# A change to a kernel

A Trainium2 kernel in Tile. Each change is traced through the code before it is run; then its result is given, and at the end why.

## The inputs

From the reference program:

~~~python
D_MODEL = 1024
BATCH = 1
SEQ = 1024
DEPTH = 1
DEC_BATCH = 8
DEC_SEQ = 8
PAST_LEN = 8192
PAGE_SIZE = 128
EPS = 1e-6
POOL_WINDOWS = (2, 4, 8, 16)
N_POOL_GROUPS = len(POOL_WINDOWS)
D_POOL = D_MODEL // 2
POOL_GROUP = D_POOL // N_POOL_GROUPS
POOL_BUF = max(POOL_WINDOWS) - 1
SSM_EXPAND = 2
D_INNER = SSM_EXPAND * D_MODEL
HEAD_DIM = 64
N_HEADS = D_INNER // HEAD_DIM
N_BC_GROUPS = 4
HEADS_PER_GROUP = N_HEADS // N_BC_GROUPS
D_STATE = 128
CONV_W = 4
D_XBC = D_INNER + 2 * N_BC_GROUPS * D_STATE
CHUNK = 128
N_BRANCH = 2
SPLITS = (D_POOL, 2 * D_POOL, 2 * D_POOL + D_INNER, 2 * D_POOL + D_INNER + D_XBC,
          2 * D_POOL + D_INNER + D_XBC + N_HEADS)
IN_COLS = 2 * D_POOL + D_INNER + D_XBC + N_HEADS + N_BRANCH * D_MODEL
kernel_name = "pool_ssd_gated_hybrid_step"
_drawn_inputs = setup_inputs
def setup_inputs(seed: int = 0) -> dict:
    key = jax.random.key(seed)
    ks = jax.random.split(key, 24)
    nrm = lambda k, shape, s: jax.random.normal(k, shape, jnp.float32) * s
    dt0 = jnp.exp(jax.random.uniform(ks[13], (DEPTH, N_HEADS), jnp.float32, np.log(1e-3), np.log(1e-1)))
    return {
        "x_prompt": nrm(ks[0], (BATCH, SEQ, D_MODEL), 1.0),
        "x_sample": nrm(ks[1], (DEC_BATCH, DEC_SEQ, D_MODEL), 1.0),
        "state_pool": nrm(ks[2], (DEPTH, DEC_BATCH, POOL_BUF, D_POOL), 1.0),
        "state_conv": nrm(ks[3], (DEPTH, DEC_BATCH, CONV_W - 1, D_XBC), 1.0),
        "state_ssm": nrm(ks[4], (DEPTH, DEC_BATCH, N_HEADS, HEAD_DIM, D_STATE), 0.5),
        "c_prompt": nrm(ks[5], (BATCH, D_MODEL), 1.0),
        "c_sample": nrm(ks[6], (DEC_BATCH, D_MODEL), 1.0),
        "w_ada": nrm(ks[7], (DEPTH, D_MODEL, 3 * D_MODEL), 0.5 * D_MODEL ** -0.5),
        "b_ada": nrm(ks[8], (DEPTH, 3 * D_MODEL), 0.02),
        "norm_g": 1.0 + nrm(ks[9], (DEPTH, D_MODEL), 0.05),
        "w_in": nrm(ks[10], (DEPTH, D_MODEL, IN_COLS), D_MODEL ** -0.5),
        "conv_w": nrm(ks[11], (DEPTH, CONV_W, D_XBC), CONV_W ** -0.5),
        "conv_b": nrm(ks[12], (DEPTH, D_XBC), 0.02),
        "dt_bias": dt0 + jnp.log(-jnp.expm1(-dt0)),
        "a_log": jnp.log(jax.random.uniform(ks[14], (DEPTH, N_HEADS), jnp.float32, 1.0, 16.0)),
        "d_skip": 1.0 + nrm(ks[15], (DEPTH, N_HEADS), 0.1),
        "ssm_norm_g": 1.0 + nrm(ks[16], (DEPTH, D_INNER), 0.05),
        "pool_w": nrm(ks[17], (DEPTH, N_POOL_GROUPS, POOL_GROUP, POOL_GROUP), POOL_GROUP ** -0.5),
        "pool_scale": 1.0 + nrm(ks[18], (DEPTH, D_POOL), 0.1),
        "w_pool_out": nrm(ks[19], (DEPTH, D_POOL, D_MODEL), D_POOL ** -0.5),
        "w_ssm_out": nrm(ks[20], (DEPTH, D_INNER, D_MODEL), D_INNER ** -0.5),
        "w_o": nrm(ks[21], (DEPTH, D_MODEL, D_MODEL), D_MODEL ** -0.5),
        "final_g": 1.0 + nrm(ks[22], (D_MODEL,), 0.05),
    }
def setup_inputs(seed=0):
    import zlib
    import numpy as np
    out = dict(_drawn_inputs(seed))
    spreads = {}
    factors = {'d_skip': 8.0, 'ssm_norm_g': 7.011, 'pool_scale': 5.987}
    for name, (base, spread) in spreads.items():
        noise = np.random.default_rng([zlib.crc32(name.encode()), seed]).standard_normal(out[name].shape)
        drawn = base * np.exp(spread * noise) if base else spread * noise
        out[name] = __import__('jax').numpy.asarray(drawn.astype(out[name].dtype))
    for name, factor in factors.items():
        out[name] = (out[name] * factor).astype(out[name].dtype)
    return out
~~~

## The kernel

This version passes the check below. Parts that the changes do not touch are left out, as marked.

~~~python
from contextlib import ExitStack
import concourse.bass as bass
import concourse.tile as tile
from concourse import mybir
from concourse.masks import make_identity
from concourse._compat import with_exitstack
F32 = mybir.dt.float32
F32R = mybir.dt.float32r
AF = mybir.ActivationFunctionType
ALU = mybir.AluOpType
PSUM = bass.MemoryType.PSUM
DRAM = bass.MemoryType.DRAM
# ... lines 13 to 17 left out
P = 128
# ... lines 19 to 21 left out
NB = 8
NS = 64
T = SEQ + NS
DI = 2048
NH = 32
# ... lines 27 to 30 left out
NC = SEQ // CH
# ... lines 32 to 40 left out
def tile_pool_ssd_step(
    ctx: ExitStack, tc: tile.TileContext,
    x_prompt, x_sample, state_pool, state_conv, state_ssm, c, vecs, late, w_ada, b_ada, w_gate, w_in, w_dt,
    a_log, pool_w, w_pool_out, w_ssm_out, w_o, final_g,
    y_prompt, y_sample, new_pool_p, new_conv, new_ssm_p, new_pool_s, new_ssm_s,
):
    nc = tc.nc
    uid = [0]
    def nm(s):
        uid[0] += 1
        return f"{s}_{uid[0]}"
# ... lines 52 to 59 left out
    def open_(name, bufs, side="left"):
# ... lines 61 to 63 left out
    def close(n=1):
        for _ in range(n):
            kept.pop().__exit__(None, None, None)
# ... lines 67 to 69 left out
    right = tc.tile_pool(name="tf", bufs=1, side="right", reuse_waits="tile")
# ... lines 71 to 77 left out
    def PB():
        return psB.tile([P, 512], F32, tag="ps", name=nm("ps"))
    def PA():
        return psA.tile([P, 512], F32, tag="mm", name=nm("mm"))
# ... lines 82 to 85 left out
    load = nc.sync.dma_start
    store_ = nc.scalar.dma_start
    mm = nc.tensor.matmul
    act = nc.scalar.activation
    V = nc.vector
    ones = const([P, P], "ones")
    nc.gpsimd.memset(ones, 1.0)
    ident = const([P, P], "ident")
    make_identity(nc, ident)
# ... lines 95 to 104 left out
    store_(c9, c)
# ... lines 106 to 122 left out
    def tiles_of(c):
        return w_in[(c if c < C_DT else c - NH) // P]
# ... lines 125 to 155 left out
    def h_tile(k, j):
        if not hb:
            hb.extend(Y4(hp) for _ in range(2))
# ... lines 159 to 169 left out
    def gemm(w, rh, rl, nk, done, blocks=GB):
        for _ in gemm_(w, rh, rl, nk, done, blocks):
            pass
    def gemm_(w, rh, rl, nk, done, blocks=GB):
        for o, n in blocks:
            ps = PA()
            terms = [(h, r, k) for h, r in ((0, rh), (1, rh), (0, rl)) for k in range(nk)]
            for j, (h, r, k) in enumerate(terms):
                mm(ps[:, :n], w[k // 4][h][:, k % 4, :], r[k][:, o:o + n], start=(j == 0), stop=(j == len(terms) - 1))
# ... lines 179 to 190 left out
    acs_d, acS_d, E_d, dts_d = dram("acs_d", [NC, NH, P]), dram("acS_d", [NB, NH, 8]), dram("E_d", [NH, NS]), dram("dts_d", [P, T])
# ... lines 192 to 201 left out
    def behind(engine, n=0):
        of = (i for i in reversed(nc.cur_bb.bb.instructions) if i.engine == engine)
        for _ in range(n):
            next(of)
        return tc.issue_after(next(of))
    def splits():
# ... lines 208 to 213 left out
        def begin(n):
            raws[n] = gas[0].tile([P, 4, P], F32, tag="pw", name=nm("pw"), bufs=2)
            with tc.issue_after(paced()):
                store_(raws[n], jobs[n][0])
        def halve(n):
            raw, gain = raws[n], jobs[n][1]
            hi = gas[0].tile([P, 4, P], F32R, tag="ph", name=nm("ph"), bufs=1)
            with tc.issue_after(paced()):
# ... lines 222 to 225 left out
                store_(jobs[n][2][:, 0], hi.bitcast(F32))
            nc.gpsimd.tensor_tensor(raw.bitcast(F32R), raw, hi.bitcast(F32), ALU.subtract)
        def end(n):
            with tc.issue_after(paced()):
                store_(jobs[n][2][:, 1], raws.pop(n))
        at = {}
# ... lines 232 to 250 left out
    def a_part(i, j):
        sl = lambda s: slice(HF * i + SB * s, HF * i + SB * s + SB)
# ... lines 253 to 255 left out
    def s4_part(k, s):
        sl = slice(HF + SB * s, HF + SB * s + SB)
        return hh_[k][:, sl], hl_[k][:, sl]
    highs = []
    def pair_w(c0, c1, pri, second, apart=False):
        def run():
            with tc.high_priority(pri):
                cols = []
                for c in (c0, c1):
# ... lines 265 to 324 left out
    turn, banks_ = [0], [(PB, PA)]
    def product(w, A, use):
        for s in range(2):
            turn[0] += 1
            p = banks_[0][turn[0] % len(banks_[0])]()[:, :SB]
            for j in range(12):
                k = j % 4
                mm(p, w[j // 8][:, k], A(k, s)[j // 4 == 1], start=(j == 0), stop=(j == 11))
            with tc.high_priority(PRI):
                use(s, p)
    def strassen(w, d0, d1, second=False):
        def tmp(tag):
            return pa.tile([P, 2, SB], F32, tag=tag, name=nm(tag))
# ... lines 338 to 345 left out
        def fourth(s, p):
            out(d1, HF, u3, s1 if second else c2)(s, p)
            add(u2, u2)(s, p)
        s1, u2, u3, c2 = tmp("s1"), tmp("u2"), tmp("u3"), tmp("c2")
        product(w[0], a_part(0, 0), lambda s, p: act(s1[:, s], p, AF.Copy))
        yield
        w = list(w)
        b21 = w.pop(1 if second else 4)
        if second:
            product(b21, a_part(0, 1), out(d0, 0, s1, c2))
            yield
        product(w[1], s_part(S2), add(s1, u2))
# ... lines 358 to 362 left out
        if not second:
            product(b21, a_part(0, 1), out(d0, 0, s1, s1))
# ... lines 365 to 368 left out
    def pair(c0, c1, f0, f1, pri=PRI, second=True, apart=False):
        def run(w):
            w, prep = w
            prep_q.remove(prep)
            for _ in prep:
                pass
            its = [f0, f1]
            for n, _ in enumerate(strassen(w, *[next(it) for it in its], second=second)):
# ... lines 377 to 383 left out
        get_w = pair_w(c0, c1, pri, second, apart)
# ... lines 385 to 391 left out
    def step():
        while later:
            if next(later[0], later) is not later:
                return
            later.pop(0)
# ... lines 397 to 404 left out
    def to_dram(func, dst):
        yield
        def done(o, n, comb, buf):
# ... lines 408 to 410 left out
            if s:
                store_(dst[:, o + n - HF:o + n], buf.rearrange("p s n -> p (s n)"))
        yield done
    def dt_w():
        raw = tfp.tile([P, KT, NH], F32, tag="dtw", name="dtw", bufs=1)
# ... lines 416 to 424 left out
    def u_unit(gi):
# ... lines 426 to 443 left out
        store_(new_pool_s[gi], stp)
        u15 = sm.tile([P, 27], F32, tag="t27", name=nm("u15"))
        act(u15[:, 0:15], up[:, SEQ:SEQ + 15], AF.Copy)
        store_(new_pool_p[gi], u15[:, 0:15])
        yield
        a, av = up, us
        ab = [GA([P, T]) for _ in range(2)]
# ... lines 451 to 471 left out
        for o, n in BLK:
            ps = PB()
            mm(ps[:, :n], pwt, d[:, o:o + n], start=True, stop=True)
# ... lines 475 to 477 left out
    def zp_unit(gi):
# ... lines 479 to 486 left out
        store_(yp_d[:, gi], sz)
# ... lines 488 to 495 left out
    ORDER1 = """
# ... lines 497 to 502 left out
        h1.0 out2.6 ada1.0 h0.0 lo1.0.V warm4 t0.0.A out1.4 h0.1 out2.0 ada1.2 t0.1.A l0.0.V warm1 ta2.0.A
        pr0.0 l0.1.V out2.5 t1.0.A pr0.1 t2.0 ta2.1.A out1.1 ada1.4 h2.0 l1.0.V ada1.6 h1.1 t2.1 l2.0.V
        pr1.0 mr1 h2.1 t1.1.A l2.1.G pr2.0 l1.1.V end1 pr2.1 md1 ta2.3.V h1.2 pr1.1 h0.3 t1.2.V t0.3.A t2.3
        ada2.0 l1.2.V h0.2 ada2.2 h2.3 t0.2.V ada2.4 hi0.1 l0.3.V l2.3.V ada2.6 h1.3 l0.2.V hi1.1 pr1.2
        t1.3.V mr2 lo1.1.V ta2.2.A end2 l1.3.G pr0.2 md2 pr0.3 t2.2 ta2.4.A lo0.1.V pr1.3 h1.4 t2.4 h0.5
        t1.4.V h2.2 ada3.0 t0.5.V h2.4 ada3.2 l2.2.V h1.5 ada3.4 l2.4.G h0.4 ada3.6 t1.5.A l0.5.V pr2.2 mr3
        dwd ta2.5.A l1.5.V t0.4.V end3 t2.5 pr2.3 l0.4.V h2.5 l1.4.G md3 pr0.4 h0.7 l2.5.V wh0 pr0.5 t0.7.V
        h0.6 wl0.V pr1.4 h1.6 tc.V h1.7 ca1.V m0.0 t0.6.A ca0.V s1h1 cb0.V s1h0 pr1.5 u0.0 cc0.V wh1 m0.1
# ... lines 511 to 519 left out
    def first():
# ... lines 521 to 525 left out
        def bank(key):
            p = free.pop(0)
            held[key] = (PA() if p == "A" else PB(), p)
            return held[key][0]
        def give(key):
            t, p = held.pop(key)
# ... lines 532 to 537 left out
        tiles = tuple(tuple(range(a, b)) for a, b in zip((0,) + XG, XG))
# ... lines 539 to 549 left out
        def unit(g, e):
# ... lines 551 to 554 left out
            for i in tiles[g]:
                n = xr[i][1]
                d = dg[0][:, i * P:i * P + n]
                if e == "V":
                    V.tensor_scalar(d, ident[:, :n], rs[:, i:i + 1], None, ALU.mult)
                else:
                    act(d, ident[:, :n], AF.Copy, scale=rs[:, i:i + 1])
        def spread(g):
            pr, c = bank(("spread", g)), 0
            for i in tiles[g]:
                n = xr[i][1]
                mm(pr[:, c:c + n], ones, dg[0][:, i * P:i * P + n], start=True, stop=True)
# ... lines 567 to 574 left out
        def turn(g, k):
# ... lines 576 to 578 left out
            for i in tiles[g]:
                nc.tensor.transpose(px[:, c:c + P], xr[i][0][:, k * P:(k + 1) * P], ident)
# ... lines 581 to 591 left out
        def warm(n):
# ... lines 593 to 599 left out
            for _ in range(n):
                mm(t[:, 256:256 + P], ones, ones, start=True, stop=True)
        mr_ = {}
        def ada(p, k0):
# ... lines 604 to 606 left out
            for k in (k0, k0 + 1):
                for j in range(4):
                    mm(pm[p][32 * j:32 * j + 32, :n], scT[:, k, :], wraw[p, k][:, j // 2, j % 2 * n:j % 2 * n + n],
# ... lines 610 to 613 left out
        def end(p):
            nc.tensor.transpose(bank(("end", p))[:, :P], mr_[p], ident)
        def md_(p):
            a, b = PARTS[p]
            pv = give(("end", p))[:, :P].rearrange("p (j b) -> p j b", j=4)
            for s in (1, 0):
                m = slice(8 * s + a, 8 * s + b)
                V.tensor_tensor(md[:, m], pv[:, 2 * s:2 * s + 2, 0:9],
                                vT[:, m].unsqueeze(2).to_broadcast([P, 2, 9]), ALU.add)
                if s:
                    V.tensor_tensor(md[:, m], md[:, m],
                                    vT[:, 16 + a:16 + b].unsqueeze(2).to_broadcast([P, 2, 9]), ALU.mult)
# ... lines 626 to 636 left out
        def scaled(b, k, eg):
            o, _, e = ends(b)
# ... lines 639 to 644 left out
        def t_(b, k, eg="V"):
# ... lines 646 to 649 left out
            V.tensor_tensor(ts_, ts_, md[:, 8 + k, 1:9].unsqueeze(2).to_broadcast([P, NB, 8]), ALU.mult)
            V.tensor_tensor(ts_, ts_, md[:, k, 1:9].unsqueeze(2).to_broadcast([P, NB, 8]), ALU.add)
# ... lines 652 to 666 left out
        def pr(b, k):
# ... lines 668 to 671 left out
            for j, (s, r) in enumerate(((0, hh_), (1, hh_), (0, hl_))):
                for t in range(2):
                    mm(held["pr", b, t][0][:, :n], w[t, k // 4][s][:, k % 4, :], r[k][:, o:o + n],
                       start=(j == k == 0), stop=(j == 2 and k == KT - 1))
        wide = []
        def sg(b, t):
# ... lines 678 to 685 left out
            store_(gs_d[t][:, o:o + n], buf[:, :n])
        def dwd():
            dtw.append(tfp.tile([P, 4, NH], F32, tag="dwd", name="dwd", bufs=1))
            minus(dtw[1], dtw[0][:, 4:8], dtw[0][:, 0:4], "V")
        def dt_mm(key, s, terms):
            ps = bank(("dt", key, s))
            for j, (ws, x, h) in enumerate(terms):
                for r in range(4):
                    c = h + s * SB
                    mm(ps[32 * r:32 * r + 32, :SB], ws(r), tf[r + x][:, c:c + SB], start=(j == 0), stop=(j == len(terms) - 1))
# ... lines 696 to 707 left out
        def dt_store(h):
            store_(dts_d[:, h:h + HF], tf[0][:, h:h + HF])
        def gt(k0):
            if k0 == 0:
                gp2.append(PC())
            for k in (k0, k0 + 1):
                for j in range(4):
                    mm(gp2[0][32 * j:32 * j + 32, :256], scT[:, k, :], gw[k][:, 256 * j:256 * j + 256],
# ... lines 716 to 720 left out
        L_, R_ = slice(0, HF), slice(HF, T)
# ... lines 722 to 739 left out
        source = {"s2": (S2, lambda k: tf[k][:, L_]), "s3": (S3, lambda k: tf[k][:, R_]), "s1": (S1, lambda k: tf[k + 4][:, R_])}
# ... lines 741 to 751 left out
        cols, diffs, sums = {}, {}, {}
# ... lines 753 to 775 left out
        def m(i, s):
            p = bank(("m", i, s))[:, :SB]
            for j in range(12):
                k = j % 4
                mm(p, w[i][j // 8][:, k], AS[i](k, s)[j // 4 == 1], start=(j == 0), stop=(j == 11))
        def tmp(tag):
            if tag not in sums:
                sums[tag] = pa.tile([P, 2, SB], F32, tag=tag, name=nm(tag))
            return sums[tag]
        def z(tag, s, half, d):
            b = sums[tag]
            act(b[:, s], b[:, s], AF.Silu)
            if s:
                store_(z_d[0][:, d, HF * half:HF * half + HF], b.rearrange("p s n -> p (s n)"))
        def u(i, s):
            p = give(("m", i, s))[:, :SB]
            if i in (0, 2):
                act(tmp(("s1", 0, "u3")[i])[:, s], p, AF.Copy)
            elif i == 1:
                V.tensor_tensor(tmp("c2")[:, s], sums["s1"][:, s], p, ALU.add)
            elif i == 3:
                V.tensor_tensor(tmp("u2")[:, s], sums["s1"][:, s], p, ALU.add)
            elif i == 4:
                V.tensor_tensor(sums["s1"][:, s], sums["u2"][:, s], p, ALU.add)
            elif i == 5:
                V.tensor_tensor(sums["c2"][:, s], sums["s1"][:, s], p, ALU.add)
                V.tensor_tensor(sums["u2"][:, s], sums["u2"][:, s], p, ALU.add)
                V.tensor_tensor(sums["u3"][:, s], sums["s1"][:, s], sums["u3"][:, s], ALU.subtract)
# ... lines 804 to 843 left out
        def loads():
            while waiting and said.issuperset(waiting[0][0]):
                waiting.pop(0)[1]()
# ... lines 847 to 851 left out
        calls.update(tb=t2, tc=t3)
# ... lines 853 to 869 left out
        in_line(every)
    def conv_unit(mc, g, row):
        stc = sm.tile([P, 24], F32, tag="stc", name=nm("stc"), bufs=4)
        load(stc, state_conv[mc])
        yield
        rp = GA([P, CW_])
        seg = rp[:, SEQ + 3:CW_].rearrange("p (b t) -> p b t", t=11)
        V.memset(rp[:, 0:3], 0.0)
        act(seg[:, :, 0:3], stc.rearrange("p (b t) -> p b t", t=3), AF.Copy)
        def done(o, n, comb, buf):
            e = min(o + n, SEQ) - o
            comb(rp[:, 3 + o:3 + o + e], 0, e)
            if e < n:
                comb(seg[:, :, 3:11], e, n, lambda t: t.rearrange("p (b t) -> p b t", t=8))
        yield done
        t27 = sm.tile([P, 27], F32, tag="t27", name=nm("t27"))
        act(t27[:, 0:24].rearrange("p (s t) -> p s t", t=3),
            rp[:, SEQ:SEQ + 88].rearrange("p (s t) -> p s t", t=11)[:, :, 0:3], AF.Copy)
        act(t27[:, 24:27], rp[:, SEQ + 88:SEQ + 91], AF.Copy)
        n = CW_ - 3
        d = GA([P, CW_])
        act(d[:, :n], rp[:, 0:n], AF.Identity, scale=cvT[:, mc:mc + 1], bias=cvT[:, 96 + mc:97 + mc])
        yield
        for k in range(1, 4):
            V.scalar_tensor_tensor(d[:, :n], rp[:, k:k + n], cvT[:, 24 * k + mc:24 * k + mc + 1], d[:, :n],
                                   ALU.mult, ALU.add)
            if k < 3:
                yield 1
        s64 = sm.tile([P, NB, 8], F32, tag="rsm", name=nm("s64"))
        act(d[:, :SEQ], d[:, :SEQ], AF.Silu)
        act(s64, d[:, SEQ + 3:CW_].rearrange("p (b t) -> p b t", t=11)[:, :, 0:8], AF.Silu)
        store_(xbc_d[g][:, :, row].rearrange("c p t -> p c t"), d[:, :SEQ].rearrange("p (c t) -> p c t", t=P))
# ... lines 902 to 908 stand in the diff
        nc.gpsimd.memset(maskS, 1.0)
        nc.gpsimd.affine_select(maskS, maskS, [[8, NB], [1, 8]], ALU.is_ge, 0.0, base=0, channel_multiplier=-1)
        nc.gpsimd.affine_select(maskS, maskS, [[-8, NB], [0, 8]], ALU.is_ge, 0.0, base=0, channel_multiplier=1)
        nc.gpsimd.tensor_copy(blkS.rearrange("p (b i) -> p b i", i=8), blk.unsqueeze(2).to_broadcast([NS, NB, 8]))
        for j, v in enumerate(("p (b a c i) -> p a b c i", "p (b c a i) -> p a b c i")):
# ... lines 914 to 923 stand in the diff
        def tmp(tag, bufs):
            return sp.tile([P, 512], F32, tag=tag, name=nm(tag), bufs=bufs)[:, :F]
        yield
        yield
        yield
        x = tmp("xd", 2)
        for c0 in (0, 4, 8):
            ps = PB()
            if c0 == 8:
                V.memset(ps[NS:, :P], 0.0)
# ... lines 934 to 945 stand in the diff
        act(A, A, AF.Exp)
        yield
        V.tensor_scalar(q, e, 2.0, None, ALU.add)
        V.reciprocal(q, q)
        V.tensor_tensor(e, e, q, ALU.mult)
        V.tensor_tensor(s2, e, e, ALU.mult)
        V.tensor_scalar(p, s2, 1.0 / 17, None, ALU.mult)
        yield
        for kk in (15, 13, 11, 9, 7, 5, 3):
            V.scalar_tensor_tensor(p, p, 1.0 / kk, s2, ALU.add, ALU.mult)
            if kk in (11, 5):
                yield
        V.scalar_tensor_tensor(p, p, 1.0, e, ALU.add, ALU.mult)
        dt = dtT.rearrange("p c h -> p (c h)")
        V.scalar_tensor_tensor(dt, p, 2.0, r, ALU.mult, ALU.add)
        a = q
        V.tensor_tensor(a.rearrange("p (c h) -> p c h", h=NH), dtT,
                        A.unsqueeze(1).to_broadcast([P, 9, NH]), ALU.mult)
        yield
        yield
        yield
        yield
        am = e[:NS, :256].rearrange("p (b h) -> p b h", h=NH)
        V.tensor_tensor(am, a[:NS, 256:F].unsqueeze(1).to_broadcast([NS, NB, NH]),
                        blk.unsqueeze(2).to_broadcast([NS, NB, NH]), ALU.mult)
        pa_ = PB()
        mm(pa_[:, :256], mask, a[:, :256], start=True, stop=True)
        mm(pa_[:NS, 256:F], maskS.rearrange("p b i -> p (b i)"), a[:NS, 256:F], start=True, stop=True)
        pt = PB()
        mm(pt[:, :256], ones, a[:, :256], start=True, stop=True)
        mm(pt[:NS, 256:F], blkS, a[:NS, 256:F], start=True, stop=True)
        pe = PB()
        mm(pe[:, :256], ones[:NS], e[:NS, :256], start=True, stop=True)
        ac = acT.rearrange("p c h -> p (c h)")
        wd = wdT.rearrange("p c h -> p (c h)")
        for n, f in ((P, slice(0, 256)), (NS, slice(256, F))):
            V.tensor_copy(ac[:n, f], pa_[:n, f])
            V.tensor_tensor(wd[:n, f], pt[:n, f], ac[:n, f], ALU.subtract)
            act(wd[:n, f], wd[:n, f], AF.Exp, scale=-1.0)
            V.tensor_tensor(wd[:n, f], wd[:n, f], dt[:n, f], ALU.mult)
        sel3 = sp.tile([NS, 2, 4, 4, 8], F32, tag="hst", name="sel3", bufs=2)
        for hf in range(2):
            nc.gpsimd.tensor_copy(sel3[:, hf], ident[:NS, 32 * hf:32 * hf + 32].rearrange("p (b i) -> p b i", i=8)
                                  .unsqueeze(2).to_broadcast([NS, 4, 4, 8]))
        wdt = wdT[:NS, 8, :]
        act(Elb.rearrange("p c h -> p (c h)"), pt[:, :256], AF.Exp, scale=-1.0)
        act(ElS.rearrange("p b h -> p (b h)"), pe[:, :256], AF.Exp, scale=-1.0)
        yield
        yield
        ps = PB()
        for hf in range(2):
            mm(ps[:, hf * NH:(hf + 1) * NH], sel3[:, hf].rearrange("p b r i -> p (b r i)"), wdt, start=True, stop=True)
        V.tensor_copy(wd3.rearrange("p a h -> p (a h)"), ps[:, :2 * NH])
        for c0 in (8, 0, 4):
            cs = range(c0, min(c0 + 4, 9))
            n = sum(P if c < 8 else NS for c in cs)
            ps = PB()
            for c in cs:
# ... lines 1004 to 1010 stand in the diff
                at = sp.tile([P, 512], F32, tag="xd", name=nm("at"), bufs=2)[:NH]
                V.tensor_copy(at[:, :n], ps[:NH, :n])
                store_(acs_d[c0:c0 + 4].rearrange("c h t -> h c t"), at.rearrange("h (c t) -> h c t", t=P))
    Es = [None, None]
    def samples_load():
        Es[1] = spt([NS, NH, 8], "dS", 1)
        load(Es[1], acS_d.unsqueeze(1).to_broadcast([NB, 8, NH, 8]))
    def samples_decay():
        dS = Es[1]
        V.tensor_tensor(dS, dS, acT[:NS, NC, :].unsqueeze(2).to_broadcast([NS, NH, 8]), ALU.subtract)
        V.tensor_scalar(dS, dS, 0.0, None, ALU.max)
        act(dS, dS, AF.Exp, scale=-1.0)
        act(Es[0], Es[0], AF.Exp, scale=-1.0)
        store_(E_d, Es[0])
    SSTEPS = 7
    def decays(dec, g, c):
        load(dec, acs_d[c, 8 * g:8 * g + 8, :].partition_broadcast(P))
    def far(dec, c):
        nc.gpsimd.affine_select(dec, dec, [[0, 8], [1, P]], ALU.is_ge, FAR, base=0, channel_multiplier=-1)
    def exps(dec, g, c):
        for h in range(8):
            act(dec[:, h], dec[:, h], AF.Exp, bias=acT[:, c, 8 * g + h:8 * g + h + 1], scale=-1.0)
    def load_E(E2, g):
        for hh in range(2):
            load(E2[64 * hh:64 * hh + 64],
                 E_d[8 * g:8 * g + 8].rearrange("(q h) t -> h q t", h=2)[hh].partition_broadcast(64))
    def inner(xd, dec, S, state=None, cE=None):
        pi = PB()
        for q in range(4):
            o = [pi[64 * hh:64 * hh + 64, q * S:(q + 1) * S] for hh in range(2)]
            for hh in range(2):
                mm(o[hh], xd[:S, 2 * q + hh, :], dec[:S, 2 * q + hh], start=True, stop=state is None)
            for hh in range(2 if state is not None else 0):
                h = 2 * q + hh
                mm(o[hh], state[:, h * 64:h * 64 + 64], cE[:, h], start=False, stop=True)
        return pi[:, :4 * S].rearrange("p (q i) -> p q i", i=S)
    def spt(shape, tag, bufs, dt=F32):
        return sp.tile(list(shape), dt, tag=tag, name=nm(tag), bufs=bufs)
# ... lines 1049 to 1057 stand in the diff
            load(xb, xbs_d[g])
        def rows(self):
            g, S, xb = self.g, NS, self.xb
            px = PB()
            for q in range(4):
                nc.tensor.transpose(px[:S, q * P:(q + 1) * P], xb[:, q], ident)
            self.xd = xd = spt([P, 8, 64], "xd", 2)
            V.tensor_tensor(xd[:S], px[:S].rearrange("p (h d) -> p h d", d=64),
                            dtT[:S, NC, 8 * g:8 * g + 8].unsqueeze(2).to_broadcast([S, 8, 64]), ALU.mult)
        def weigh(self):
            g, S, xb = self.g, NS, self.xb
            self.dec = dec = spt([P, 640], "dec", 2)[:S, :512].rearrange("p (h t) -> p h t", t=S)
            pc = PB()
            mm(pc[:S, :S], xb[:, 4], xb[:, 5], start=True, stop=True)
            cb = pc[:S, S:2 * S]
            V.tensor_tensor(cb, pc[:S, :S], maskS.rearrange("p b i -> p (b i)"), ALU.mult)
            V.tensor_tensor(dec.rearrange("p h (b i) -> p h b i", i=8),
                            Es[1][:, 8 * g:8 * g + 8].unsqueeze(2).to_broadcast([S, 8, NB, 8]),
                            cb.rearrange("p (b i) -> p b i", i=8).unsqueeze(1).to_broadcast([S, 8, NB, 8]), ALU.mult)
        def spread(self, hf):
            xb = self.xb
            rep = spt([P, 5, 4, 4, 8], "xw", 1)
            for b in range(4):
                o = 32 * hf + 8 * b
                nc.gpsimd.tensor_copy(rep[:, :, b], xb[:, 0:5, o:o + 8].unsqueeze(2).to_broadcast([P, 5, 4, 8]))
            cz = spt([P, 4, 32], "cz", 2)
            V.memset(cz, 0.0)
            V.tensor_copy(cz[:, :, 0:8], xb[:, 5, 32 * hf:32 * hf + 32].rearrange("p (b i) -> p b i", i=8))
            self.half[hf] = rep, cz
        def split(self, hf):
            g = self.g
            rep, cz = self.half[hf]
            px = PB()
            for q in range(4):
                nc.tensor.transpose(px[:, q * P:(q + 1) * P], rep[:, q].rearrange("p b r i -> p (b r i)"), ident)
            pb = PB()
            nc.tensor.transpose(pb[:, :P], rep[:, 4].rearrange("p b r i -> p (b r i)"), ident)
            xs = spt([P, 8, 64], "xw", 1)
            V.tensor_tensor(xs, px.rearrange("p (h d) -> p h d", d=64),
                            wd3[:, hf, 8 * g:8 * g + 8].unsqueeze(2).to_broadcast([P, 8, 64]), ALU.mult)
            both = spt([P, 640], "dec", 2, F32R)
            xh, Bx = both[:, :512], both[:, 512:]
            xsf = xs.rearrange("p h d -> p (h d)")
            for j, (t, x) in enumerate(((xh, xsf), (Bx, pb[:, :P]))):
                act(t, x, AF.Copy)
                V.scalar_tensor_tensor(t, t.bitcast(F32), lowr[:, j:j + 1], x, ALU.mult, ALU.add)
            self.half[hf] = xh, Bx, cz
        def within(self):
            g, xb = self.g, self.xb
            self.E2 = spt([P, 4, NS], "E2", 1)
            load_E(self.E2, g)
            self.t = t = spt([P, 4, P], "xd", 2)[:, :, :NS]
            for q in range(4):
                act(t[:, q], xb[:, q], AF.Copy, scale=Dv[:, 4 * g + q:4 * g + q + 1])
            V.tensor_tensor(t, inner(self.xd, self.dec, NS), t, ALU.add)
# ... lines 1113 to 1130 stand in the diff
        def end(self, hf):
            pn = PB()
            for q in range(4):
                nc.tensor.transpose(pn[:, q * P:(q + 1) * P], self.yo[:, q * P:(q + 1) * P], ident)
            tn = spt([P, 4, 32], "tn", 1)
            V.tensor_tensor(tn.rearrange("p q (b i) -> p q b i", i=8),
                            pn.rearrange("p (q b i) -> p q b i", q=4, i=32)[:, :, :, 0:8],
                            self.E2[:, :, 32 * hf:32 * hf + 32].rearrange("p q (b i) -> p q b i", i=8), ALU.mult)
            th = self.t[:, :, 32 * hf:32 * hf + 32]
            V.tensor_tensor(th, th, tn, ALU.add)
            if hf:
                store_(ys_d[self.g], self.t)
    def all_samples():
# ... lines 1144 to 1151 stand in the diff
        gs_[0].spread(0)
        yield
        gs_[0].split(0)
        gs_[0].weigh()
        yield
        for g, m in enumerate(gs_):
            n = gs_[g + 1] if g + 1 < NG else None
            if g:
# ... lines 1160 to 1179 stand in the diff
                n.begin()
# ... lines 1181 to 1201 stand in the diff
    def cc(m):
        return C_X + m * P
    def xpair(g, i):
        m = 4 * g + 2 * i
        return pair(cc(m), cc(m + 1), conv_unit(m, g, 2 * i), conv_unit(m + 1, g, 2 * i + 1))
    def bcpair(g):
        return pair(cc(16 + g), cc(20 + g), conv_unit(16 + g, g, 4), conv_unit(20 + g, g, 5))
    def upair(gi):
        return pair(C_UP + gi * P, C_ZP + gi * P, u_unit(gi), zp_unit(gi), second=False)
    def gpair(c0, func, d, second=False):
        return pair(c0, c0 + P, to_dram(func, d[0]), to_dram(func, d[1]), PRI, second, second)
    zpairs = [gpair(C_Z + m * P, AF.Silu, (z_d[m // 4][:, m % 4], z_d[m // 4][:, m % 4 + 1]), m == 2) for m in range(0, 16, 2)]
    gpairs = [gpair(C_G + m * P, AF.Sigmoid, gp_d[m:m + 2]) for m in range(0, 8, 2)]
    gpairs += [gpair(C_G + D + m * P, AF.Sigmoid, gs_d[m:m + 2]) for m in range(2, 8, 2)]
    light = zpairs + gpairs
    heavy = [upair(3)]
    for g in range(NG):
        heavy += [xpair(g, 0), xpair(g, 1), bcpair(g)]
        if g < 3:
            heavy.append(upair(2 - g))
    LAST = 10
    hst = [None] * NG
    CKL = ("sz", "v")
    def ckt(shape, tag, bufs=2):
        return (cl if tag in CKL else ca if tag in ("dec", "xb", "cE", "bc") else ck).tile(list(shape), F32, tag=tag, name=nm(tag), bufs=bufs)
    def finish(g, o, S, v, sz, y=None):
        V.tensor_tensor(v, v if y is None else y, sz, ALU.mult)
        yhc = yh[g][:, :, o:o + S]
        act(yhc, v, AF.Copy)
        act(sz, v, AF.Square)
        nc.gpsimd.tensor_tensor(yl[g][:, :, o:o + S], v, yhc.bitcast(F32), ALU.subtract)
        nc.gpsimd.tensor_tensor(sz[:, 0:2], sz[:, 0:2], sz[:, 2:4], ALU.add)
# ... lines 1234 to 1247 left out
    def load_sz(j):
        g, c = divmod(j, NC)
        szs.append(ckt([P, 4, P], "sz", 3))
        load(szs[-1], z_d[g][:, :, c * P:c * P + P])
    def chunk(g, c):
# ... lines 1253 to 1260 left out
        yield
        if c > 0:
            cE = ckt([P, 8, P], "cE")
            act(cE, dec, AF.Exp, scale=-1.0)
        if g > 0 or c > 0:
            far(dec, c)
            exps(dec, g, c)
            yield
        px = PB()
        for q in range(4):
            nc.tensor.transpose(px[:, q * P:(q + 1) * P], xb[:, q], ident)
        pbc = PB()
        nc.tensor.transpose(pbc[:, :P], Bf, ident)
        mm(pbc[:, P:2 * P], Bf, Cf, start=True, stop=True)
        bt = ckt([P, P], "bt", 2)
        act(bt, pbc[:, :P], AF.Copy)
        if c > 0:
            act(pbc[:, 2 * P:3 * P], Cf, AF.Copy)
        pxv = px.rearrange("p (h d) -> p h d", d=64)
        heads = slice(8 * g, 8 * g + 8)
        xd = ckt([P, 8, 64], "xd", 2)
        V.tensor_tensor(xd, pxv, dtT[:, c, heads].unsqueeze(2).to_broadcast([P, 8, 64]), ALU.mult)
        xw = ckt([P, 8, 64], "xw", 1)
        V.tensor_tensor(xw, pxv, wdT[:, c, heads].unsqueeze(2).to_broadcast([P, 8, 64]), ALU.mult)
        if g == c == 0:
            yield
            far(dec, c)
            exps(dec, g, c)
        V.tensor_tensor(dec, dec, pbc[:, P:2 * P].unsqueeze(1).to_broadcast([P, 8, P]), ALU.mult)
        if c > 0:
            V.tensor_tensor(cE, cE, pbc[:, 2 * P:3 * P].unsqueeze(1).to_broadcast([P, 8, P]), ALU.mult)
        yield
# ... lines 1293 to 1300 stand in the diff
        else:
            nc.gpsimd.tensor_tensor(hn.rearrange("p (h d) -> p h d", d=64), hst[g].rearrange("p (h d) -> p h d", d=64),
                                    Elb[:, c, heads].unsqueeze(2).to_broadcast([P, 8, 64]), ALU.mult)
            V.tensor_tensor(hn, hn, pu, ALU.add)
        hst[g] = hn
        for q in range(4):
            V.scalar_tensor_tensor(pi[:, q], xb[:, q], Dv[:, 4 * g + q:4 * g + q + 1], pi[:, q], ALU.mult, ALU.add)
        yield
        finish(g, o, P, xb, szs.pop(0), pi)
        if c == NC - 1:
            store_(new_ssm_p[g], hn)
    def p_split():
        ph, pl = Y4(hs), Y4(hs)
        ph_.extend(ph[:, gi] for gi in range(4))
        pl_.extend(pl[:, gi] for gi in range(4))
        for gi in range(4):
            load(pl[:, gi].bitcast(F32), yp_d[:, gi])
        yield
        for gi in range(4):
            act(ph[:, gi], pl[:, gi].bitcast(F32), AF.Copy)
        yield
        for gi in range(4):
            y = pl[:, gi].bitcast(F32)
            (nc.gpsimd if gi % 2 == 0 else V).tensor_tensor(pl[:, gi], y, ph[:, gi].bitcast(F32), ALU.subtract)
        yield
    ph_, pl_ = [], []
    p_in = p_split()
    def run_units(units, ahead=1, beside=None):
        pend = {}
        widx = [i for i, u in enumerate(units) if u[0] is not None]
        nxt = 0
        done_w = 0
        for i, (pf, run) in enumerate(units):
            if pf is not None:
# ... lines 1335 to 1338 left out
                it = run(pend.pop(i))
                for _ in it or ():
# ... lines 1341 to 1348 left out
    def weave(main, side):
        out, j = [], 0
        for i, u in enumerate(main):
# ... lines 1352 to 1356 left out
    def to_conv():
        nonlocal right
        right.__exit__(None, None, None)
        right = tc.tile_pool(name="ga", bufs=1, side="right", reuse_waits="tile")
        gas.append(right.__enter__())
    def to_ssd():
        nonlocal right, sd, sp, mask, maskS, blkS, dtT, acT, wdT, wd3, lowr, Elb, ElS
# ... lines 1364 to 1370 left out
        dtT, acT, wdT = one([P, 9, NH], "dtT"), one([P, 9, NH], "acT"), one([P, 9, NH], "wdT")
        wd3, lowr, Elb, ElS = one([P, 2, NH], "wd3"), one([P, 2], "lowr"), one([P, NC, NH], "Elb"), one([P, NB, NH], "ElS")
        right = tc.tile_pool(name="sp", bufs=2, side="right", reuse_waits="tile")
        sp = right.__enter__()
# ... lines 1375 to 1378 left out
    sd = sp = mask = maskS = blkS = dtT = acT = wdT = wd3 = lowr = Elb = ElS = None
    first()
    banks_[0] = (PA, PB, PA, PB, PA, PB, PC)
# ... lines 1382 to 1384 left out
    units.append(plain(lambda: [None for _ in pre]))
# ... lines 1386 to 1389 left out
    banks_[0] = (PB, PA)
# ... lines 1391 to 1424 left out
    def to_chunks():
        nonlocal right, ca
        right.__exit__(None, None, None)
        right = tc.tile_pool(name="ca", bufs=3, side="right", reuse_waits="tile")
# ... lines 1429 to 1436 left out
    for _ in side:
# ... lines 1438 to 1441 left out
    for _ in p_in:
# ... lines 1443 to 1445 left out
    right = tc.tile_pool(name="ck", bufs=2, side="right", reuse_waits="tile")
    ck = right.__enter__()
    for shape, tag, bufs in (((P, P), "bt", 2), ((P, 8, 64), "xd", 2), ((P, 8, 64), "xw", 1), ((P, 512), "ph", 3),
# ... lines 1449 to 1451 left out
    def P_unit(m):
        def run(w):
            sg = first_g.pop(0)
# ... lines 1455 to 1460 left out
            store_(m1_d[m], sg)
# ... lines 1462 to 1484 left out
    def pieces():
        ws = first_ws
        nxt = len(ws)
        for i, (pf, run) in enumerate(prods):
# ... lines 1489 to 1491 left out
            yield from run(ws.pop(i))
# ... lines 1493 to 1495 left out
    def wo_splits():
        outs = []
        def part(o, k, t):
            hi = ck.tile([P, 512], F32R, tag="ph", name=nm("ph"), bufs=3)
            act(hi, t, AF.Copy)
            store_(wo_d[o][:, 0, k], hi.bitcast(F32))
            nc.gpsimd.tensor_tensor(t.bitcast(F32R), t, hi.bitcast(F32), ALU.subtract)
            outs.append((wo_d[o][:, 1, k], t))
        def out():
            while outs:
                load(*outs.pop(0))
        left_, right_ = slice(0, 512), slice(512, 1024)
# ... lines 1508 to 1559 left out
    for _ in range(FRONT - 1):
# ... lines 1561 to 1590 left out
    for _ in wos:
        pass
    for _ in range(BEFORE):
        next(pc_)
    right.__exit__(None, None, None)
    while right_all:
        right_all.pop().__exit__(None, None, None)
# ... lines 1598 to 1608 left out
    for o, n in GB:
        s = slice(o, o + n)
        act(sq_h[:, s], sq_acc[:, s], AF.Copy)
        V.tensor_tensor(sq_l[:, s], sq_acc[:, s], sq_h[:, s].bitcast(F32), ALU.subtract)
    for o, n in GB:
        ps = PB()
        mm(ps[:, :n], ones_r, sq_h[:, o:o + n], start=True, stop=False)
        mm(ps[:, :n], ones_r, sq_l[:, o:o + n], start=False, stop=True)
# ... lines 1617 to 1619 left out
    for _ in pc_:
# ... lines 1621 to 1623 left out
    lo_, up_ = slice(0, 512), slice(512, 1024)
# ... lines 1625 to 1667 left out
    def m_done(m):
        if m <= 4:
            gate_times_rstd(m + 3)
        r = gates.pop(m)
# ... lines 1672 to 1674 left out
        def done(o, n, ps):
            s = slice(o, o + n)
            V.tensor_tensor(a[:, s], ps[:, :n], a[:, s], ALU.add)
            if m < 7:
                s = slice(0, T)
# ... lines 1680 to 1684 left out
    def tail_unit(m):
        pf, run_ = S_unit(3, m, m_done)
        def run(w):
            for _ in run_(w):
# ... lines 1689 to 1692 left out
    def w2k(tag, dt=F32):
        return wp.tile([P, 512], dt, tag=tag, name=nm("half"), bufs=4)
# ... lines 1695 to 1702 left out
    for half in range(2):
        load(ga[half], gate_d[0:1, half * 512:half * 512 + 512].squeeze(0).partition_broadcast(P))
# ... lines 1705 to 1714 left out
    for half in range(2):
        nc.gpsimd.tensor_tensor(selS[:, 64 * half:64 * half + 64], ident[:, 0:64], ident[:, 64:128], ALU.add)
    top = [R() for _ in range(3)] + [hs.tile([P, T], F32, tag="sq", name="top3", bufs=1)]
    C1 = [(t[:, lo_], t[:, up_]) for t in top]
    w4 = [w2k("wlo") for _ in range(4)]
    C2 = [(w4[0], w4[1]), (w4[2], w4[3])] + [(t[:, lo_], t[:, up_]) for t in (M(), M())]
    bank = [0]
    def ring():
        bank[0] += 1
        return (PC if bank[0] % 5 == 1 else PB)()
    def product_(ah, al, y, use, on=None, first=True, last=True, cuts=lambda i: ((0, 512),)):
        for i in range(4):
            r = slice(i * P, i * P + P)
            for c0, cw in cuts(i):
                ps = (on[i] if on else ring())[:, :cw]
                for k in range(4):
                    hi, lo = ah(k)[:, r], al(k)[:, r]
                    mm(ps, hi, y[:, k, c0:c0 + cw], start=(first and k == 0), stop=False)
                    mm(ps, hi, y[:, k, 512 + c0:512 + c0 + cw], start=False, stop=False)
                    mm(ps, lo, y[:, k, c0:c0 + cw], start=False, stop=(last and k == 3))
                with tc.high_priority():
                    use(i, c0, cw, ps)
            yield
    def rows_of(ps, half, y, start=True, stop=True):
        for k in range(4):
            for t in (lo_, up_):
                mm(ps, sh[half][:, k], y[:, k, t], start=(start and k == 0 and t is lo_),
                   stop=(stop and k == 3 and t is up_))
    def all_(it):
        for _ in it:
# ... lines 1745 to 1748 left out
    px, py, pz = PA(), PA(), PA()
    def plus_x(r, half):
        nc.gpsimd.dma_start((C1 + C2)[r][half], xp_[r * P:(r + 1) * P, (lo_, up_)[half]], accum_op=ALU.add)
    def first_(i, c0, cw, ps):
# ... lines 1753 to 1766 left out
    def sixth(i, c0, cw, ps):
# ... lines 1768 to 1775 left out
    def fifth_(i, c0, cw, ps):
# ... lines 1777 to 1796 left out
    for half in range(2):
        c = slice(half * 512, half * 512 + 512)
        pr = slice(64 * half, 64 * half + 64)
        load(fgs[pr], final_g[c].partition_broadcast(64))
        for b in range(NB):
            load(gsm[64 * half + 8 * b:64 * half + 8 * b + 8, :], gate_d[b + 1:b + 2, c].squeeze(0).partition_broadcast(8))
    s3_ = const([P, 20], "s3_")
    def known(i, half):
        c = (C1 + C2)[i][half]
        act(acc[4][:, lo_], c, AF.Square, accum_out=s3_[:, i:i + 1])
        V.tensor_scalar(s3_[:, i:i + 1], s3_[:, i:i + 1], 1.0 / D, EPS, ALU.mult, ALU.add)
        nc.gpsimd.tensor_tensor(c, c, fg[:, half * 512:half * 512 + 512], ALU.mult)
    def add_gated(c, half, s_, ps, sign=ALU.add):
        V.tensor_tensor(ps, ps, ga[half][:, s_], ALU.mult)
        V.tensor_tensor(c[:, s_], c[:, s_], ps, sign)
    def second_(i, c0, cw, ps):
        add_gated(C1[i][0], 0, slice(0, 512), ps)
# ... lines 1814 to 1820 left out
    for half in range(2):
        load(xs_[64 * half:64 * half + 64], xsr[:, half * 512:half * 512 + 512])
    def sample_rows():
# ... lines 1824 to 1827 left out
        pq = PA()
        for half in range(2):
            mm(pq[64 * half:64 * half + 64, :], selS[:, 64 * half:64 * half + 64], (q0, q1)[half], start=True, stop=True)
# ... lines 1831 to 1834 left out
        ps = PA()
        mm(ps[:, 0:1], selS, sso[:, 8:9], start=True, stop=True)
# ... lines 1837 to 1839 left out
        for half in range(2):
            store_(ysr[:, half * 512:half * 512 + 512], gsm[64 * half:64 * half + 64])
        yield
    held = []
    def end_row(i, half, c0, cw, ps, sign):
        c, other = (C1 + C2)[i][half], (C1 + C2)[i][1 - half]
        s = slice(c0, c0 + cw)
        add_gated(c, half, s, ps, sign)
        t = acc[5][:, lo_]
        out, o = y_prompt[i * P:(i + 1) * P, :], half * 512
        rl, sq = sso[:, i:i + 1], s3_[:, 8 + i:9 + i]
        last = i == 7
        act(t[:, :cw], c[:, s], AF.Square, accum_out=sq if c0 == 0 else s3_[:, 16:17])
        if last:
            (V if c0 else nc.gpsimd).tensor_tensor(c[:, s], c[:, s], fg[:, o + c0:o + c0 + cw], ALU.mult)
            if c0 == 0:
# ... lines 1856 to 1858 left out
            held.pop()()
        act(rl, sq, AF.Sqrt, bias=s3_[:, i:i + 1], scale=1.0 / D)
        V.reciprocal(rl, rl)
        def scale():
# ... lines 1863 to 1868 left out
            store_(out[:, 512 - o:1024 - o], other)
# ... lines 1870 to 1876 left out
    def third_(i, c0, cw, ps):
        end_row(i, 1, c0, cw, ps, ALU.add)
    for n, _ in enumerate(product_(of4(s4h), of4(s4l), yb22, third_)):
        if n in (0, 2):
            next(sample)
    def fourth_(i, c0, cw, ps):
        end_row(4 + i, 0, c0, cw, ps, ALU.subtract)
    for n, _ in enumerate(product_(of4(a22h), of4(a22l), yt4, fourth_,
# ... lines 1885 to 1888 left out
_INS = ['x_prompt', 'x_sample', 'state_pool', 'state_conv', 'state_ssm', 'c', 'vecs', 'late', 'w_ada', 'b_ada', 'w_gate', 'w_in',
        'w_dt', 'a_log', 'pool_w', 'w_pool_out', 'w_ssm_out', 'w_o', 'final_g']
_OUTS = [(1024, 1024), (8, 8, 1024), (4, 128, 15), (24, 128, 27), (4, 128, 512), (4, 128, 120), (4, 8, 128, 512)]
def _laid_out(a):
# ... lines 1893 to 1900 left out
    return dict(
# ... lines 1902 to 1904 left out
        state_ssm=a["state_ssm"].reshape(8, 4, 512, 128).transpose(1, 0, 3, 2),
# ... lines 1906 to 1922 left out
def kernel(**inputs):
# ... lines 1924 to 1933 left out
    for i, shape in enumerate(_OUTS):
# ... lines 1935 to 1939 left out
~~~

## The check

Each version is built for the chip and then run in the instruction-level simulator with its race detector on. The run must end, and the outputs must be finite and agree with the reference within bounds. A version can fail by a data race, a semaphore race, a deadlock, NaN or inf, wrong values, a read of memory that it has not written, or a refusal by the build. The simulator fills memory that was never written with NaN and refuses most reads of bytes that still belong to an earlier tile. Tile gives a tile its slot at its first write; tiles of one tag take their slots in the order in which the code first writes them, while other ready work may be reordered; a deadlock over slots is found when the kernel is built. The race detector takes semaphore waits and drains, with what follows from them, as order. Queue order serves between TensorE's matmuls and transposes, except in the row-tile case below; on another engine it does not order a compute instruction's write after an earlier compute instruction's read, whatever the distance. It also counts as data races, when nothing orders them, two engines on one PSUM bank and 32-partition quadrant, reads included; two matmuls from different row tiles of one tiling mode into one bank and quadrant; and two Pool instructions in which different Q7 cores both read or both write the same 16 partitions, the cores being counted from each operand's start partition. A wait on an engine's compute instruction covers its earlier compute instructions. Most reads of SBUF or PSUM bytes last written under another tensor's name are refused, padding included.

## Change 1, to the kernel above

~~~diff
--- before.py
+++ after.py
@@ -902,7 +902,7 @@
         store_(xbs_d[g][:, row], s64.rearrange("p b t -> p (b t)"))
         store_(new_conv[mc], t27)
         yield 1
-    H0B = 6
+    H0B = 3
     def dt_end():
         nc.gpsimd.memset(mask, 1.0)
         nc.gpsimd.affine_select(mask, mask, [[1, P]], ALU.is_ge, 0.0, base=0, channel_multiplier=-1)
@@ -914,10 +914,10 @@
             V.tensor_reduce(lowr[:, j:j + 1], ident.rearrange(v, b=4, a=2, c=2)[:, 1], axis=mybir.AxisListType.XYZ, op=ALU.add)
         V.tensor_scalar(lowr, lowr, -1.0, None, ALU.mult)
         F = 9 * NH
-        s0 = [sp.tile([P, 512], F32, tag="h0", name=nm("s0"), bufs=H0B) for _ in range(2)]
+        s0 = sp.tile([P, 2, 512], F32, tag="h0", name="s0", bufs=H0B)
         s1 = sp.tile([P, NS], F32, tag="bt", name="s1", bufs=1)
         for j in range(2):
-            load(s0[j], dts_d[:, 512 * j:512 * j + 512])
+            load(s0[:, j], dts_d[:, 512 * j:512 * j + 512])
         load(s1, dts_d[:, SEQ:])
         A = sp.tile([P, NH], F32, tag="A", name="A", bufs=1)
         load(A, a_log[0].partition_broadcast(P))
@@ -934,12 +934,14 @@
             cs = range(c0, min(c0 + 4, 9))
             for c in cs:
                 n = P if c < 8 else NS
-                nc.tensor.transpose(ps[:n, (c - c0) * P:(c - c0 + 1) * P], s0[c // 4][:, c % 4 * P:c % 4 * P + P] if c < 8 else s1, ident)
+                nc.tensor.transpose(ps[:n, (c - c0) * P:(c - c0 + 1) * P], s0[:, c // 4, c % 4 * P:c % 4 * P + P] if c < 8 else s1, ident)
             V.tensor_reduce(x[:, c0 * NH:(c0 + len(cs)) * NH].rearrange("p (c h) -> p c h", h=NH),
                             ps[:, :len(cs) * P].rearrange("p (c r h) -> p c h r", r=4, h=NH),
                             axis=mybir.AxisListType.X, op=ALU.add)
         yield
-        r, e, q, s2, p = tmp("xd", 2), tmp("xw", 1), tmp("h0", H0B), tmp("h0", H0B), tmp("hT", 1)
+        r, e, p = tmp("xd", 2), tmp("xw", 1), tmp("hT", 1)
+        qs = sp.tile([P, 2, 512], F32, tag="h0", name="qs", bufs=H0B)
+        q, s2 = qs[:, 0, :F], qs[:, 1, :F]
         V.tensor_scalar(r, x, 0.0, None, ALU.max)
         act(e, x, AF.Abs)
         act(e, e, AF.Exp, scale=-1.0)
@@ -1004,7 +1006,7 @@
                 m = P if c < 8 else NS
                 nc.tensor.transpose(ps[:NH, (c - c0) * P:(c - c0) * P + m], acT[:m, c, :], ident[:m, :m])
             if c0 == NC:
-                Es[0] = sp.tile([P, 512], F32, tag="h0", name=nm("E"), bufs=H0B)[:NH, :NS]
+                Es[0] = sp.tile([P, 2, 512], F32, tag="h0", name="E", bufs=H0B)[:NH, 0, :NS]
                 V.tensor_copy(Es[0], ps[:NH, :n])
                 store_(acS_d.rearrange("b h t -> h b t"), Es[0].rearrange("h (b t) -> h b t", t=8))
             else:
@@ -1049,9 +1051,10 @@
     class Samples:
         def __init__(self, g):
             self.g, self.h0, self.half = g, {}, {}
-        def load_h0(self, j):
-            self.h0[j] = h0 = spt([P, 512], "h0", H0B)
-            load(h0, state_ssm[self.g, j])
+        def load_h0(self, i):
+            self.h0[i] = h0 = spt([P, 2, 512], "h0", H0B)
+            for a in range(2):
+                load(h0[:, a], state_ssm[self.g, 2 * i + a])
         def begin(self):
             g = self.g
             self.xb = xb = spt([P, 6, NS], "hst", 2)
@@ -1113,18 +1116,22 @@
         def state(self, hf):
             self.po = PC()
             for b in range(4):
-                mm(self.po[32 * b:32 * b + 32, :], self.half[hf][2][:, b, :], self.h0[4 * hf + b], start=True, stop=True)
-        def update(self, j):
-            g, (hf, b) = self.g, divmod(j, 4)
+                mm(self.po[32 * b:32 * b + 32, :], self.half[hf][2][:, b, :], self.h0[2 * hf + b // 2][:, b % 2], start=True, stop=True)
+        def update(self, hf, e):
+            g = self.g
             xh, Bx, _ = self.half[hf]
-            h0 = self.h0.pop(j)
-            r = slice(32 * b, 32 * b + 32)
-            pu = PB()
-            mm(pu, Bx[r], xh[r], start=True, stop=True)
-            hv = h0.rearrange("p (h d) -> p h d", d=64)
-            nc.gpsimd.tensor_tensor(hv, hv, ElS[:, j, 8 * g:8 * g + 8].unsqueeze(2).to_broadcast([P, 8, 64]), ALU.mult)
-            V.tensor_tensor(h0, h0, pu, ALU.add)
-            store_(new_ssm_s[g, j], h0)
+            c = slice(256 * e, 256 * e + 256)
+            pus = [PB() for _ in range(2)]
+            for b in (0, 2, 1, 3):
+                r = slice(32 * b, 32 * b + 32)
+                mm(pus[b // 2][:, 256 * (b % 2):256 * (b % 2) + 256], Bx[r], xh[r, c], start=True, stop=True)
+            for i, pu in enumerate(pus):
+                j = 4 * hf + 2 * i
+                h0 = self.h0[2 * hf + i]
+                hv = h0[:, :, c].rearrange("p a (h d) -> p a h d", d=64)
+                nc.gpsimd.tensor_tensor(hv, hv, ElS[:, j:j + 2, 8 * g + 4 * e:8 * g + 4 * e + 4].unsqueeze(3).to_broadcast([P, 2, 4, 64]), ALU.mult)
+                V.tensor_tensor(h0[:, :, c], h0[:, :, c], pu.rearrange("p (a x) -> p a x", a=2), ALU.add)
+                store_(new_ssm_s[g, j:j + 2, :, c].rearrange("a p x -> p a x"), h0[:, :, c])
         def out(self):
             self.yo = spt([P, 512], "hT", 1)
             act(self.yo, self.po, AF.Copy)
@@ -1144,8 +1151,8 @@
         gs_ = [Samples(g) for g in range(NG)]
         samples_load()
         gs_[0].begin()
-        for j in range(4):
-            gs_[0].load_h0(j)
+        for i in range(2):
+            gs_[0].load_h0(i)
         yield
         samples_decay()
         gs_[0].rows()
@@ -1160,20 +1167,18 @@
                 gs_[g - 1].end(1)
                 m.split(0)
             m.within()
-            m.load_h0(4)
-            m.load_h0(5)
+            if g:
+                m.load_h0(1)
             yield
             m.state(0)
             m.out()
-            m.update(0)
-            m.update(1)
+            m.update(0, 0)
             yield
-            m.update(2)
-            m.update(3)
+            m.update(0, 1)
             m.spread(1)
-            m.load_h0(6)
-            m.load_h0(7)
+            m.load_h0(2)
             yield
+            m.load_h0(3)
             m.end(0)
             m.split(1)
             if n:
@@ -1181,21 +1186,16 @@
             yield
             m.state(1)
             m.out()
-            m.update(4)
-            m.update(5)
+            m.update(1, 0)
             if n:
                 n.load_h0(0)
-                n.load_h0(1)
             yield
             if n:
                 n.rows()
                 n.spread(0)
-            m.update(6)
-            m.update(7)
+            m.update(1, 1)
             if n:
                 n.weigh()
-                n.load_h0(2)
-                n.load_h0(3)
             yield
         gs_[-1].end(1)
         yield
@@ -1293,8 +1293,8 @@
         if c == 0:
             yh[g], yl[g] = [Y4(hs if g % 2 else hp) for _ in range(2)]
         pu = PC()
+        mm(pu, bt, xw.rearrange("p h d -> p (h d)"), start=True, stop=True)
         pi = inner(xd, dec, P, *((hst[g], cE) if c > 0 else ()))
-        mm(pu, bt, xw.rearrange("p h d -> p (h d)"), start=True, stop=True)
         hn = ckt([P, 512], "hst", 2)
         if c == 0:
             act(hn, pu, AF.Copy)
~~~

### Trace

1. The hunks, in order.
- `H0B` goes from 6 to 3, the slot count of tag "h0" in pool `sp`.
- `s0` becomes one `[P, 2, 512]` tile; the two loads write `s0[:, j]`.
- The transposes index `s0[:, c // 4, ...]`; `q` and `s2` become the halves of one tile `qs`.
- `Es[0]` becomes `[:NH, 0, :NS]` of a `[P, 2, 512]` tile.
- `load_h0(i)` loads batches `2 * i` and `2 * i + 1` into one tile.
- `state` re-indexes `h0`. `update(hf, e)` handles four batches and 256 columns, with two `PB()` tiles and four matmuls on partition slices `r`.
- Three hunks of `all_samples` move the `load_h0` and `update` calls.
- In `chunk`, `mm(pu, bt, ...)` moves ahead of `inner`.

2. Space. Before: 6 slots × 512 × 4 B = 12288 B per partition. After: 3 × 1024 × 4 B = 12288 B. SBUF use is unchanged. `update` holds two "ps" tiles at once, and `dt_end` already holds three (`pa_`, `pt`, `pe`), so two fit by that count.

3. `dt_end` indices. For c = 0, 5, 7 the source is `s0[:, 0, 0:128]`, `s0[:, 1, 128:256]`, `s0[:, 1, 384:512]`, all written by the two loads. F = 288 is below 512, so `q` and `s2` lie inside `qs`. `V.tensor_scalar(q, e, 2.0, ...)` writes `q` and `V.tensor_tensor(s2, e, e, ...)` writes `s2` before any read. `V.tensor_copy(Es[0], ps[:NH, :n])` writes 32 × 64 elements, exactly the view that is later read.

4. Slots of "h0" at the start. First writes come in the order `s0`, `qs`, `E`, then g0 tiles 0 and 1. The first three fill the slots. Tile 0 needs `s0` released, which the transposes do. Tile 1 needs `qs` released; its last readers are `am` and the matmuls on `a`, all earlier in `dt_end`. Tile 2 needs `E` released by `store_(E_d, Es[0])` in `samples_decay`, written before `load_h0(2)`. None of these releases depends on an h0 load.

5. Slots in the loop. Can a load wait on a release that stands behind it? For g = 0: `load_h0(3)` follows `update(0, 1)`, which releases tiles 0 and 1. `n.load_h0(0)` follows `update(1, 0)` with tiles 2 and 3 live, making three. For g = 1: `m.load_h0(1)` follows g0's `update(1, 1)`, which releases 2 and 3. Then `load_h0(2)` makes at most three, and `load_h0(3)` follows `update(0, 1)`. For g = 3 there is no `n`. The count never passes 3, and each release is written ahead of the load that needs it.

6. `state`. For hf = 0, b = 0..3 reads tile 0 a = 0, 1 and tile 1 a = 0, 1, batches 0 to 3. For hf = 1 it reads tiles 2 and 3, batches 4 to 7. Both tiles are loaded before each call: tile 1 before the `yield` ahead of `state(0)`, tile 3 before `state(1)`. The update writes `h0` after `state` reads it, and Tile tracks that write-after-read.

7. The arithmetic of `update`. For hf = 1, e = 1, i = 1: j = 6, tile 3, heads `8g + 4` to `8g + 7`, columns 256:512, which are heads 4 to 7 at 64 each. `pus[1]` holds b = 2 in columns 0:256 and b = 3 in 256:512, matching a = 0, 1 and batches 6, 7. Both halves of each bank are written before the add. Each matmul has start and stop set, so clearing the bank's bits leaves the other half's data intact, as the Trainium skill's page "PSUM — Partial Sum Buffer" states. The Pool multiply has SBUF operands, all from partition 0; the Vector add takes one PSUM input. The store has runs of 256 fp32 and names each element once. The Trainium skill does not say whether a 256-column float32r operand differs in legality from a 512-column one.

8. The four matmuls. `Bx[r]` and `xh[r, c]` start at partition 32b and span 32 partitions. The Trainium skill's page "TensorE: Matmul & The Clock Gate" states that the row position follows the operands' start partition and that matmuls in distinct row groups run concurrently. So b = 0..3 are four row tiles of one tiling mode. The output has 128 partitions, since `Bx` has 128 columns. In issue order:
- b = 0: row 0, `pus[0][:, 0:256]`.
- b = 2: row 64, `pus[1][:, 0:256]`.
- b = 1: row 32, `pus[0][:, 256:512]`.
- b = 3: row 96, `pus[1][:, 256:512]`.

9. Do two row tiles meet in one bank? `PB()` is `[P, 512]` fp32, 2048 B per partition, one bank. b = 0 and b = 1 write `pus[0]` on all four quadrants from rows 0 and 32; b = 2 and b = 3 do the same in `pus[1]`. The old code took a fresh `pu = PB()` per batch, so each row tile had its own tile, and that separation is gone.

10. Does anything order b = 0 before b = 1? The PSUM page says different row tiles cannot access one bank at once, that software must synchronise them, and that disjoint columns still collide. Tile gives two TensorE instructions queue order only, and the check does not accept queue order across row tiles. All four matmuls read the same tile `both`, written by `split` before b = 0, so any wait for inputs is met at b = 0. b = 2 may wait for the slot of `pus[1]`, but that wait is on an earlier tile's readers and does not follow from b = 0's completion. The one matmul placed between the pair is neither a wait nor a drain. The Vector add waits on both and orders nothing between them. The pair is unordered, first in `update(0, 0)` of g = 0, and again in all 16 calls.

11. The `chunk` swap. `pu` comes from `PC()` and `pi` from `PB()`, separate live tiles and so separate banks. `bt` and `xw` are written before the `yield` above the moved line. Neither matmul reads the other's output, so the order changes no value.

12. Weighing. Space, slot counts, indices and values close in steps 2 to 7 and 11, so the printed lines show no ground for a refusal or a deadlock at build. The row-tile conflict of steps 8 to 10 is present on every schedule, because no wait lies between the two writers of `pus[0]`. The forecast is a data race, a PSUM bank conflict between the b = 0 and b = 1 matmuls of the first `update`.

Verdict before the run: it fails with a data race (chance of passing: 7 in 100).

### Result

The version failed with a data race.

~~~text
PsumBankConflict: PSUM bank conflict (core 0): PE WRITE(ps_1321_8303) and the earlier PE WRITE(ps_1321_8303) both use PSUM bank 6, partitions 0-31, and nothing orders them: the earlier instruction is PE instruction #4575 and engine PE is only synchronized with PE instructions through #4522. PSUM collision: two Tensor Engine matmuls from different row tiles (stationary operands at SBUF partitions 0 and 32, tiling mode 32x128) write the same PSUM bank quadrant (partitions 0-127 and 0-127) without ordering. The PE array runs different row tiles of one tiling mode concurrently; on trn2 this is NRT error 1004 (PSUM_COLLISION) at 4 or more fp32 columns per matmul and silently wrong sums at 1-2 columns.
Prior Instruction I-8305 :  PE Matmult wait:S[DVE_49]>=747 out=[dt.float32@ps_1321_8303_set:[[512, 128], [1, 256]]] in=[dt.float32r@dec_1285_8108_set:[[640, 32], [1, 256]], dt.float32r@dec_1285_8108_set+512:[[640, 32], [1, 128]]] start_tensor_calc=True stop_tensor_calc=True tile_size=(32, 128) tile_position=(0, 0) 
Current Instruction I-8307 :  PE Matmult out=[dt.float32@ps_1321_8303_set+256:[[512, 128], [1, 256]]] in=[dt.float32r@dec_1285_8108_set+20480:[[640, 32], [1, 256]], dt.float32r@dec_1285_8108_set+20992:[[640, 32], [1, 128]]] start_tensor_calc=True stop_tensor_calc=True tile_size=(32, 128) tile_position=(32, 0)  update:S[PE_49]+=3
~~~

## Trying a fix

Steps 8 to 10 found this fault. I-8305 (`tile_position=(0, 0)`) and I-8307 (`(32, 0)`, byte offset 1024 of each partition's row) are b = 0 and b = 1 in `pus[0]`, `ps_1321_8303`, bank 6. A repair can give each row tile its own PSUM tile; `e` choosing the batch pair needs only two.

~~~diff
--- before.py
+++ after.py
@@ -1121,16 +1121,16 @@
             g = self.g
             xh, Bx, _ = self.half[hf]
-            c = slice(256 * e, 256 * e + 256)
+            j = 4 * hf + 2 * e
+            h0 = self.h0.pop(2 * hf + e)
             pus = [PB() for _ in range(2)]
-            for b in (0, 2, 1, 3):
+            for a, pu in enumerate(pus):
+                b = 2 * e + a
                 r = slice(32 * b, 32 * b + 32)
-                mm(pus[b // 2][:, 256 * (b % 2):256 * (b % 2) + 256], Bx[r], xh[r, c], start=True, stop=True)
-            for i, pu in enumerate(pus):
-                j = 4 * hf + 2 * i
-                h0 = self.h0[2 * hf + i]
-                hv = h0[:, :, c].rearrange("p a (h d) -> p a h d", d=64)
-                nc.gpsimd.tensor_tensor(hv, hv, ElS[:, j:j + 2, 8 * g + 4 * e:8 * g + 4 * e + 4].unsqueeze(3).to_broadcast([P, 2, 4, 64]), ALU.mult)
-                V.tensor_tensor(h0[:, :, c], h0[:, :, c], pu.rearrange("p (a x) -> p a x", a=2), ALU.add)
-                store_(new_ssm_s[g, j:j + 2, :, c].rearrange("a p x -> p a x"), h0[:, :, c])
+                mm(pu, Bx[r], xh[r], start=True, stop=True)
+            hv = h0.rearrange("p a (h d) -> p a h d", d=64)
+            nc.gpsimd.tensor_tensor(hv, hv, ElS[:, j:j + 2, 8 * g:8 * g + 8].unsqueeze(3).to_broadcast([P, 2, 8, 64]), ALU.mult)
+            for a, pu in enumerate(pus):
+                V.tensor_tensor(h0[:, a], h0[:, a], pu, ALU.add)
+            store_(new_ssm_s[g, j:j + 2].rearrange("a p x -> p a x"), h0)
         def out(self):
             self.yo = spt([P, 512], "hT", 1)
~~~

Each 512-column matmul now fills its own bank, and a reused bank is first freed by the Vector add that read it. The two calls per `hf` still cover four batches and all 512 columns. The count stays at two "ps" tiles a call and three h0 slots, with tiles 0 and 2 released one call sooner. What remains is a second fault hidden behind the first, in the slot order or the `chunk` swap; the recount found none, so passing is likely. Chance of passing: 88 in 100.

The patched version passed the check.

The pass confirms that the collision is gone and that no slot deadlock, second race or wrong value was behind it; the patched version was not run on a chip. The patch cures the fault, one bank per row tile. It gives up the 256-column split, the Vector add over two batches and four row tiles in a call; the paired tiles, Pool multiply and store stay. The `chunk` swap was not tested alone.

## Why change 1 failed

The rule comes from the message and from the Trainium skill's page "PSUM — Partial Sum Buffer": two matmuls from different row tiles of one tiling mode may not write one bank and quadrant unordered. The message shows that disjoint column halves do not help. Before the change, `pu = PB()` per batch gave each row tile its own bank. A chip would be harmed too: 256 columns are above the threshold of 4, so it reports error 1004 (not run).

The trace in hindsight. Step 10 decided it, on steps 8 and 9, and the message bears them out: the wait it prints stands on the b = 0 matmul, none on b = 1. Step 12 goes further than step 10 with "no wait lies between the two writers": step 10 allows b = 2, issued between them, a slot wait, and what counts is that this wait does not follow from b = 0's completion. The failing run settles the doubt of step 7, since the build accepted the 256-column float32r operands; it also raised no slot deadlock, as steps 4 and 5 forecast, and the patched version passed with the same order of `load_h0` calls. Step 2 inferred the "ps" slot count, as the `psB` pool line is left out; step 11 took `PC()` as a separate tile without its definition. That the reported pair is the first `update` of g = 0 is likely; the message does not say.

To carry over. When a change packs several matmul outputs into column halves of one PSUM tile, check the start partition of each matmul's operands. Matmuls from different row tiles of one tiling mode that write the same 32-partition quadrant of one bank need separate PSUM tiles or, between them, an explicit drain or a wait that follows from the first one's completion, since TensorE queue order does not separate them.
